# Hand-synchronised MoE MLP: finer hand-over of the late second-layer weights, and grouped output stores moved to the SP queue

A Trainium2 kernel in Tile, reviewed for correctness before it was run.

## The reference

~~~python
import numpy as np
def setup_inputs():
    n_experts, capacity, hidden, expert_hidden = 8, 256, 512, 2048
    return {
        "x": np.random.randn(n_experts, capacity, hidden).astype(np.float32),
        "w1": np.random.randn(n_experts, hidden, expert_hidden).astype(np.float32),
        "w2": np.random.randn(n_experts, expert_hidden, hidden).astype(np.float32),
        "b1": np.random.randn(n_experts, expert_hidden).astype(np.float32),
        "b2": np.random.randn(n_experts, hidden).astype(np.float32),
    }
def reference(x: np.ndarray, w1: np.ndarray, w2: np.ndarray,
              b1: np.ndarray, b2: np.ndarray) -> np.ndarray:
    h = np.matmul(x, w1) + b1[:, np.newaxis, :]
    h = np.maximum(h, 0)
    return (np.matmul(h, w2) + b2[:, np.newaxis, :]).astype(np.float32)
import numpy as _np_drawn
_drawn = setup_inputs
def setup_inputs():
    _np_drawn.random.seed(5911908)
    return _drawn()
~~~

## The kernel before

This version passed the check below.

~~~python
from contextlib import ExitStack
import concourse.bass as bass
import concourse.tile as tile
from concourse import bass_utils, mybir
from concourse._compat import with_exitstack
@with_exitstack
def kernel_body(
    ctx: ExitStack,
    tc: tile.TileContext,
    x: bass.AP,
    w1: bass.AP,
    w2: bass.AP,
    b1: bass.AP,
    b2: bass.AP,
    out: bass.AP,
):
    nc = tc.nc
    fp32 = mybir.dt.float32
    fp16 = mybir.dt.float16
    relu = mybir.ActivationFunctionType.Relu
    PE = mybir.EngineType.PE
    E, T, H = x.shape
    M = w1.shape[2]
    P = 128
    nTB = T // P
    nKC = H // P
    nJ = M // P
    half = nJ // 2
    TURN = half - 1
    B = 32
    nB = P // B
    LAG = 3
    NW = 3
    NPH = 4
    GROUPS = {0: 4, 4: 2}
    HALVED = (E - 2, E - 1)
    X_LOADS = {2: 2, 4: 4}
    group_of = {first + i: (first, n) for first, n in GROUPS.items() for i in range(n)}
    def sbuf(name, shape, dtype):
        return ctx.enter_context(nc.sbuf_tensor(name, shape, dtype))
    def sem(name):
        return ctx.enter_context(nc.semaphore(name=name))
    ones1 = sbuf("ones1", [1, P], fp16)
    warm = sbuf("warm", [1, P], fp16)
    b2_sb = sbuf("b2_sb", [1, (LAG + E) * H], fp16)
    b1_rows = sbuf("b1_rows", [E * nB, M // nB], fp32)
    b1T = sbuf("b1T", [P, nJ * B + nB - 1], fp32)
    w1_sb = sbuf("w1_sb", [P, NW * nKC * M], fp16)
    w2_sb = sbuf("w2_sb", [P, NW * nJ * H], fp16)
    xT = sbuf("xT", [P, 2 * nKC * T], fp16)
    hT = sbuf("hT", [P, (LAG + 1) * nJ * T], fp16)
    x32 = [sbuf(f"x32_{e}", [P, nTB, H], fp32) for e in range(2)]
    x16 = {}
    for e in range(2):
        x16[e] = (sbuf(f"x_{e}", [P, nTB, H], fp16), 0, nTB)
    x_group = {}
    for first, n in X_LOADS.items():
        R = n * T // P
        x_group[first] = sbuf(f"x_{first}", [P, R, H], fp16)
        for i in range(n):
            x16[first + i] = (x_group[first], i * (P // n), R)
    results = {}
    for first, n in GROUPS.items():
        t = sbuf(f"out_{first}", [P, n * nTB, H], fp32)
        for i in range(n):
            results[first + i] = t
    results[E - 2], results[E - 1] = x32
    ph = ctx.enter_context(nc.psum_tensor("ph", [P, NPH, H], fp32))
    po = ctx.enter_context(nc.psum_tensor("po", [P, 2 * nTB * H], fp32))
    landed = {}
    def load(engine, key, **kw):
        landed[key] = sem(f"d_{key}")
        engine.dma_start(**kw).then_inc(landed[key], 16)
    s_b1 = sem("b1T")
    s_xT = sem("xT")
    s_ph = sem("ph")
    s_credit = sem("ph_free")
    s_po = sem("po")
    s_out = [sem(f"out{tb}") for tb in range(nTB)]
    s_go = sem("weights")
    s_last = sem("last_stores")
    nc.vector.sem_inc(s_last, 16 * len(HALVED))
    s_first = sem("first_loads")
    def transposes(e):
        t, p0, R = x16[e]
        n = R // nTB
        if e >= 2:
            first = max(f for f in X_LOADS if f <= e)
            nc.vector.wait_ge(landed[f"x{first}"], 16)
            nc.vector.wait_ge(s_ph, nJ * (e - 1))
        mine = xT[:, e % 2 * nKC * T : (e % 2 + 1) * nKC * T].rearrange("p (kc t) -> p kc t", kc=nKC)
        last = None
        for g in range(T // R // B):
            src = t[p0 + B * g : p0 + B * (g + 1)]
            for b in range(nB):
                block = src[:, :, b * (H // nB) : (b + 1) * (H // nB)].rearrange(
                    "p (n tb) (i kc) -> p tb kc n i", tb=nTB, kc=nKC)
                dst = mine[b * B : (b + 1) * B].rearrange(
                    "p kc (tb g i n) -> p tb g kc n i", tb=nTB, i=B, n=n)
                if n == 1:
                    last = nc.vector.transpose(out=dst[:, :, g, :, 0, :], in_=block[:, :, :, 0, :])
                    continue
                for tb in range(nTB):
                    last = nc.vector.transpose(out=dst[:, tb, g], in_=block[:, tb])
        return last
    nc.vector.memset(ones1[:], 1.0)
    tc.keep_in_program_order(nc.scalar.activation(out=warm[:], in_=ones1[:], func=relu).then_inc(s_first, 1))
    tc.keep_in_program_order(nc.scalar.dma_start(
        out=b1_rows[:], in_=b1.rearrange("e (b i) -> (e b) i", b=nB)))
    for e in range(2):
        tc.keep_in_program_order(nc.sync.dma_start(
            out=x32[e][:], in_=x[e].rearrange("(p tb) h -> p tb h", tb=nTB)))
    nc.vector.tensor_copy(out=x16[0][0][:], in_=x32[0][:])
    transposes(0)
    tc.keep_in_program_order(nc.scalar.copy(out=x16[1][0][:], in_=x32[1][:]))
    section = ctx.enter_context(ExitStack())
    by_hand = section.enter_context(tc.tile_critical(
        sync_engine=mybir.EngineType.SP, no_gpsimd_drain=True))
    def load_x(first):
        n = X_LOADS[first]
        R = n * T // P
        load(nc.gpsimd, f"x{first}", out=x_group[first][:],
             in_=x[first : first + n].rearrange("e (p r) h -> (e p) r h", r=R))
    def load_w1(e):
        if e >= NW:
            nc.gpsimd.wait_ge(s_ph, nJ * (e - NW + 1))
        at = e % NW * nKC * M
        load(nc.gpsimd, f"w1_{e}",
             out=w1_sb[:, at : at + nKC * M].rearrange("p (kc m) -> p kc m", kc=nKC),
             in_=w1[e].rearrange("(p kc) m -> p kc m", kc=nKC))
    def load_w2(e):
        if e >= NW:
            nc.gpsimd.wait_ge(s_po, nTB * (e - NW + 1))
        dst = w2_sb[:, e % NW * nJ * H : (e % NW + 1) * nJ * H].rearrange("p (j h) -> p j h", j=nJ)
        src = w2[e].rearrange("(p j) h -> p j h", j=nJ)
        cuts = (0, half, nJ) if e in HALVED else (0, nJ)
        for lo, hi in zip(cuts, cuts[1:]):
            load(nc.gpsimd, f"w2_{e}_{lo}", out=dst[:, lo:hi], in_=src[:, lo:hi])
    def flush(first):
        n = GROUPS[first]
        for tb in range(nTB):
            nc.gpsimd.wait_ge(s_out[tb], first + n)
        load(nc.gpsimd, f"out{first}", in_=results[first][:],
             out=out[first : first + n].rearrange("e (p r) h -> (e p) r h", r=n * nTB))
    nc.gpsimd.wait_ge(s_first, 1)
    load_w1(0)
    load(nc.gpsimd, "b2", out=b2_sb[:, LAG * H :],
         in_=b2.rearrange("e h -> (e h)").rearrange("(o f) -> o f", o=1))
    for s in range(1, E + LAG - 1):
        if s < E:
            if s in X_LOADS:
                load_x(s)
            load_w1(s)
        if s >= LAG:
            load_w2(s - LAG)
    load_w2(E - 1)
    tc.wait_critical_data_deps()
    for first in GROUPS:
        flush(first)
    nc.vector.sem_inc(s_last, -16 * len(HALVED))
    nc.vector.sem_inc(s_xT, 1)
    for b in range(nB):
        turned = nc.vector.transpose(
            out=b1T[b * B : (b + 1) * B, nB - 1 - b : nB - 1 - b + nJ * B],
            in_=b1_rows[:].rearrange("r (i j) -> r j i", j=nJ),
        )
    turned.then_inc(s_b1, 1)
    def evict(e, tb):
        engine = nc.vector if tb else nc.scalar
        copy = nc.vector.tensor_copy if tb else nc.scalar.copy
        first, n = group_of.get(e, (e, 1))
        rows = P // n
        at = (e - first) * rows
        engine.wait_ge(s_po, nTB * e + tb + 1)
        for k in range(n):
            bank = (e % 2 * nTB + tb) * H
            last = copy(out=results[e][at : at + rows, k * nTB + tb, :],
                        in_=po[k * rows : (k + 1) * rows, bank : bank + H])
        last.then_inc(s_out[tb], 1)
    for s in range(E + LAG):
        if s + 1 < E:
            transposes(s + 1).then_inc(s_xT, 1)
        if s >= LAG:
            evict(s - LAG, 1)
    nc.scalar.wait_ge(s_b1, 1)
    for s in range(E + LAG):
        if s < E:
            split = group_of.get(s, (s, 1))[1]
            if s > LAG:
                nc.scalar.wait_ge(s_po, nTB * (s - LAG))
            for j in range(nJ):
                mine = hT[:, s % (LAG + 1) * nJ * T : (s % (LAG + 1) + 1) * nJ * T]
                bias_at = j * B + s * nB + nB - 1
                nc.scalar.wait_ge(s_ph, nJ * s + j + 1)
                nc.scalar.activation(
                    out=mine.rearrange("p (tb j k i) -> p j tb k i", tb=nTB, j=nJ, k=split)[:, j],
                    in_=ph[:, j % NPH, 0:T].rearrange("p (tb i k) -> p tb k i", tb=nTB, k=split),
                    func=relu,
                    bias=b1T[:, bias_at : bias_at + 1],
                    scale=1.0,
                ).then_inc(s_credit, 1)
        if s >= LAG:
            evict(s - LAG, 0)
    for first in GROUPS:
        nc.scalar.wait_ge(landed[f"out{first}"], 16)
    def go(key, n=1):
        nc.sync.wait_ge(landed[key], 16)
        nc.sync.sem_inc(s_go, n)
    def store(e, p0, p1, engine):
        dst = out[e].rearrange("(p r) h -> p r h", r=nTB)
        engine.dma_start(out=dst[p0:p1], in_=results[e][p0:p1]).then_inc(s_last, 16)
    for s in range(E + LAG):
        if s == 0:
            nc.sync.wait_ge(landed["b2"], 16)
        if s < E:
            nc.sync.wait_ge(s_xT, s + 1)
            go(f"w1_{s}")
        e = s - LAG
        if e >= 2:
            for tb in range(nTB):
                nc.sync.wait_ge(s_out[tb], e - 1)
        if e >= 0 and e not in HALVED:
            go(f"w2_{e}_0", 2)
        elif e == E - 2:
            go(f"w2_{e}_0")
            go(f"w2_{e}_{half}")
        elif e == E - 1:
            go(f"w2_{e}_0")
            for tb in range(nTB):
                nc.sync.wait_ge(s_out[tb], e)
            store(E - 2, 0, P, nc.sync)
            go(f"w2_{e}_{half}")
    for tb in range(nTB):
        nc.sync.wait_ge(s_out[tb], E)
    store(E - 1, 0, P, nc.sync)
    nc.tensor.sem_inc(s_credit, NPH)
    def take(s, n=1):
        nc.tensor.wait_ge(s, n).then_inc(s, -n)
    def at(value, most):
        return nc.tensor.snap(value.with_bounds(min_val=0, max_val=most))
    with nc.Fori(0, E + LAG, 1, engines=[PE]) as s:
        nc.tensor.wait_ge(s_credit, NPH)
        w_at = at(s % NW * (nKC * M), (NW - 1) * nKC * M)
        with nc.tensor.If(s < E):
            x_at = at(s % 2 * (nKC * T), nKC * T)
            take(s_go)
            with nc.Fori(w_at, w_at + nJ, half, engines=[PE]) as w_from:
                w_from = w_from.with_bounds(min_val=0, max_val=(NW - 1) * nKC * M + half)
                for j in range(half):
                    for kc in range(nKC):
                        last = nc.tensor.matmul(
                            ph[:, j % NPH, 0:T],
                            w1_sb[:, bass.ds(w_from + (kc * M + j), P, nJ)],
                            xT[:, bass.ds(x_at + kc * T, T)],
                            start=(kc == 0),
                            stop=(kc == nKC - 1),
                        )
                        if kc == 0:
                            last.wait_op(s_credit, j + 1, "sem-ge")
                    last.then_inc(s_ph, 1)
                nc.tensor.sem_inc(s_credit, -half)
        with nc.tensor.If(s >= LAG):
            h_at = at((s + 1) % (LAG + 1) * (nJ * T), LAG * nJ * T)
            bank_at = at((s + 1) % 2 * (nTB * H), nTB * H)
            banks = [po[:, bass.ds(bank_at + tb * H, H)] for tb in range(nTB)]
            def second(tb, h_from, w2_from, j, stop=False):
                return nc.tensor.matmul(
                    banks[tb],
                    hT[:, bass.ds(h_from + (tb * nJ + j) * P, P)],
                    w2_sb[:, bass.ds(w2_from + j * H, H)],
                    start=False,
                    stop=stop,
                )
            nc.tensor.wait_ge(s_go, 1)
            for tb in range(nTB):
                nc.tensor.matmul(banks[tb], ones1[:], b2_sb[:, bass.ds(s * H, H)], start=True, stop=False)
            with nc.Fori(h_at, h_at + 2 * TURN * P, TURN * P, engines=[PE]) as h_from:
                h_from = h_from.with_bounds(min_val=0, max_val=LAG * nJ * T + TURN * P)
                w2_from = at((h_from - h_at) * (H // P) + w_at, ((NW - 1) * nJ + TURN) * H)
                nc.tensor.wait_ge(s_go, 1)
                for tb in range(nTB):
                    for j in range(TURN):
                        second(tb, h_from, w2_from, j)
                nc.tensor.sem_inc(s_go, -1)
            for tb in range(nTB):
                for j in range(2 * TURN, nJ):
                    last = second(tb, h_at, w_at, j, stop=(j == nJ - 1))
                last.then_inc(s_po, 1)
    section.close()
    landing = nc.scalar.nop().wait_op(s_last, 16 * len(HALVED), "sem-ge")
    tc.add_manual_dep(landing.ins, by_hand.name, mybir.DependencyInfo(
        mybir.DependencyClass.NoSync, mybir.DependencyReason.DATA), reason="behind the section")
_INS = ['x', 'w1', 'w2', 'b1', 'b2']
_OUTS = [((8, 256, 512), 'float32')]
def kernel(**inputs):
    import numpy as _np
    import concourse.bacc as _bacc
    import concourse.tile as _tile
    from concourse import mybir as _mybir
    from concourse.bass_utils import run_bass_kernel_spmd as _run
    nc = _bacc.Bacc("TRN2", target_bir_lowering=False, num_devices=1)
    arrays, args = {}, []
    for name in _INS:
        a = _np.ascontiguousarray(inputs[name])
        if a.dtype.kind in "iu":
            a = a.astype(_np.int64)
        arrays[f"in_{name}_dram"] = a
        args.append(nc.dram_tensor(f"in_{name}_dram", a.shape, _mybir.dt.from_np(a.dtype), kind="ExternalInput").ap())
    for i, (shape, dtype) in enumerate(_OUTS):
        dt = _mybir.dt.from_np(_np.dtype(dtype))
        args.append(nc.dram_tensor(f"out_{i}_dram", shape, dt, kind="ExternalOutput").ap())
    with _tile.TileContext(nc) as tc:
        kernel_body(tc, *args)
    r = _run(nc, [arrays], core_ids=[0])
    got = tuple(r.results[0][f"out_{i}_dram"] for i in range(len(_OUTS)))
    return got[0]
~~~

## The change

The change shortens the tail of the kernel, where the second matmul waits for the last `w2` loads. The second matmul now runs as two turns of six `j` blocks plus a tail of four. Each part takes its own unit of `s_go`, and `CUTS` splits the last three experts' `w2` loads so that work starts as pieces land. The grouped stores of experts 0 to 5 leave the gpsimd queue and are issued from SP before the last weight hand-over. Their completion is counted in `s_last` together with the two late stores.

~~~diff
--- before.py
+++ after.py
@@ -25,16 +25,17 @@
     nTB = T // P
     nKC = H // P
     nJ = M // P
     half = nJ // 2
-    TURN = half - 1
+    TURN = 6
     B = 32
     nB = P // B
     LAG = 3
     NW = 3
     NPH = 4
     GROUPS = {0: 4, 4: 2}
-    HALVED = (E - 2, E - 1)
+    LATE = (E - 2, E - 1)
+    CUTS = {E - 3: (0, half, nJ), E - 2: (0, half, nJ), E - 1: (0, TURN, 2 * TURN, nJ)}
     X_LOADS = {2: 2, 4: 4}
     group_of = {first + i: (first, n) for first, n in GROUPS.items() for i in range(n)}
     def sbuf(name, shape, dtype):
         return ctx.enter_context(nc.sbuf_tensor(name, shape, dtype))
@@ -78,9 +79,10 @@
     s_po = sem("po")
     s_out = [sem(f"out{tb}") for tb in range(nTB)]
     s_go = sem("weights")
     s_last = sem("last_stores")
-    nc.vector.sem_inc(s_last, 16 * len(HALVED))
+    STORES = len(LATE) + len(GROUPS)
+    nc.vector.sem_inc(s_last, 16 * STORES)
     s_first = sem("first_loads")
     def transposes(e):
         t, p0, R = x16[e]
         n = R // nTB
@@ -132,17 +134,11 @@
         if e >= NW:
             nc.gpsimd.wait_ge(s_po, nTB * (e - NW + 1))
         dst = w2_sb[:, e % NW * nJ * H : (e % NW + 1) * nJ * H].rearrange("p (j h) -> p j h", j=nJ)
         src = w2[e].rearrange("(p j) h -> p j h", j=nJ)
-        cuts = (0, half, nJ) if e in HALVED else (0, nJ)
+        cuts = CUTS.get(e, (0, nJ))
         for lo, hi in zip(cuts, cuts[1:]):
             load(nc.gpsimd, f"w2_{e}_{lo}", out=dst[:, lo:hi], in_=src[:, lo:hi])
-    def flush(first):
-        n = GROUPS[first]
-        for tb in range(nTB):
-            nc.gpsimd.wait_ge(s_out[tb], first + n)
-        load(nc.gpsimd, f"out{first}", in_=results[first][:],
-             out=out[first : first + n].rearrange("e (p r) h -> (e p) r h", r=n * nTB))
     nc.gpsimd.wait_ge(s_first, 1)
     load_w1(0)
     load(nc.gpsimd, "b2", out=b2_sb[:, LAG * H :],
          in_=b2.rearrange("e h -> (e h)").rearrange("(o f) -> o f", o=1))
@@ -154,11 +150,9 @@
         if s >= LAG:
             load_w2(s - LAG)
     load_w2(E - 1)
     tc.wait_critical_data_deps()
-    for first in GROUPS:
-        flush(first)
-    nc.vector.sem_inc(s_last, -16 * len(HALVED))
+    nc.vector.sem_inc(s_last, -16 * STORES)
     nc.vector.sem_inc(s_xT, 1)
     for b in range(nB):
         turned = nc.vector.transpose(
             out=b1T[b * B : (b + 1) * B, nB - 1 - b : nB - 1 - b + nJ * B],
@@ -200,13 +194,16 @@
                     scale=1.0,
                 ).then_inc(s_credit, 1)
         if s >= LAG:
             evict(s - LAG, 0)
-    for first in GROUPS:
-        nc.scalar.wait_ge(landed[f"out{first}"], 16)
     def go(key, n=1):
         nc.sync.wait_ge(landed[key], 16)
         nc.sync.sem_inc(s_go, n)
+    def flush(first):
+        n = GROUPS[first]
+        nc.sync.dma_start(
+            out=out[first : first + n].rearrange("e (p r) h -> (e p) r h", r=n * nTB),
+            in_=results[first][:]).then_inc(s_last, 16)
     def store(e, p0, p1, engine):
         dst = out[e].rearrange("(p r) h -> p r h", r=nTB)
         engine.dma_start(out=dst[p0:p1], in_=results[e][p0:p1]).then_inc(s_last, 16)
     for s in range(E + LAG):
@@ -218,19 +215,18 @@
         e = s - LAG
         if e >= 2:
             for tb in range(nTB):
                 nc.sync.wait_ge(s_out[tb], e - 1)
-        if e >= 0 and e not in HALVED:
-            go(f"w2_{e}_0", 2)
-        elif e == E - 2:
-            go(f"w2_{e}_0")
-            go(f"w2_{e}_{half}")
-        elif e == E - 1:
-            go(f"w2_{e}_0")
-            for tb in range(nTB):
-                nc.sync.wait_ge(s_out[tb], e)
-            store(E - 2, 0, P, nc.sync)
-            go(f"w2_{e}_{half}")
+        if e >= 0:
+            starts = CUTS.get(e, (0, nJ))[:-1]
+            for piece, lo in enumerate(starts):
+                if e == E - 1 and lo == starts[-1]:
+                    for first in GROUPS:
+                        flush(first)
+                    for tb in range(nTB):
+                        nc.sync.wait_ge(s_out[tb], e)
+                    store(E - 2, 0, P, nc.sync)
+                go(f"w2_{e}_{lo}", 3 - piece if lo == starts[-1] else 1)
     for tb in range(nTB):
         nc.sync.wait_ge(s_out[tb], E)
     store(E - 1, 0, P, nc.sync)
     nc.tensor.sem_inc(s_credit, NPH)
@@ -281,14 +277,15 @@
                 for tb in range(nTB):
                     for j in range(TURN):
                         second(tb, h_from, w2_from, j)
                 nc.tensor.sem_inc(s_go, -1)
+            take(s_go)
             for tb in range(nTB):
                 for j in range(2 * TURN, nJ):
                     last = second(tb, h_at, w_at, j, stop=(j == nJ - 1))
                 last.then_inc(s_po, 1)
     section.close()
-    landing = nc.scalar.nop().wait_op(s_last, 16 * len(HALVED), "sem-ge")
+    landing = nc.scalar.nop().wait_op(s_last, 16 * STORES, "sem-ge")
     tc.add_manual_dep(landing.ins, by_hand.name, mybir.DependencyInfo(
         mybir.DependencyClass.NoSync, mybir.DependencyReason.DATA), reason="behind the section")
 _INS = ['x', 'w1', 'w2', 'b1', 'b2']
 _OUTS = [((8, 256, 512), 'float32')]
~~~

## The check

The check is the build for the chip, then a run in the instruction-level simulator with its race detector on. The run must end, and the outputs must be finite and agree with the reference within bounds. The ways it can end:

A. it passes
B. a data race: two accesses to the same memory (SBUF, PSUM or DRAM) that nothing orders, a PSUM bank conflict among them
C. a semaphore race: a wait that different increments can meet, or an increment or clear that is not ordered with a wait and can change what the wait sees
D. deadlock or hang: instructions wait on each other for ever, whether the build finds the cycle, the simulator stops, or the run times out
E. NaN or inf turns up in an output or on the way
F. wrong values: finite, but they differ from the reference by more than the check allows
G. a read of memory that was never written or still holds another tile's data, or an access out of bounds
H. the build refuses the kernel: no space, an operand or instruction that the hardware rules do not allow, or a check of the builder such as low-precision accumulation
I. the chip stops the program with an error

## The review, before the run

**`s_go` counts.** Per expert, PE takes one unit for `w1`, one per turn of the two-trip `Fori`, and one in the new `take(s_go)`, so three for `w2`.
- SP gives `3 - piece if lo == starts[-1] else 1`. Uncut experts get 3, experts 5 and 6 get 1+2, and expert 7 gets 1+1+1.
- The totals are 8 + 24 = 32 on both sides.
- Only SP increments and only PE decrements, in the same order (`w1_s`, then `w2_{s-3}`). If SP runs ahead, no wait is met by the wrong unit.

**Pieces against reads of `w2_sb`.** The turns read j 0–5 and 6–11; the tail reads 12–15.
- Experts 5 and 6 are cut at 8. Turn one needs only the first piece. Turn two's unit arrives with the second piece, and so does the tail's.
- Expert 7 is cut at 6 and 12, exactly the turn borders.
- `load_w2` and `go` build their keys from the same `CUTS`, so `w2_7_0`, `w2_7_6` and `w2_7_12` all exist. Each load has its own semaphore and SP waits for the full 16.

**Reuse of `w2_sb`.** gpsimd waits `s_po` at `nTB * (e - NW + 1)`, which is 10 for expert 7, so expert 4 has finished in slot 1. The increment sits on the tail's last matmul of each `tb`, after every earlier read.

**Indices.** `TURN * P` is 768, and 768 × 4 = 3072 = 6 × 512, so the hT and `w2` offsets advance together.
- The largest `hT` end in the turns is 12288 + 768 + 21·128 + 128 = 15872, within 16384.
- The largest `w2` end in the turns is 19456 + 3072 = 22528, within 24576.
- The declared bounds scale with `TURN`. The `w1` loop uses `half` and is untouched.

**PSUM `po`.** Every j from 0 to 15 is visited once per `tb`. The bias matmul opens each bank with `start=True`, and the rest accumulate.
- The Trainium skill's PSUM page warns of two open groups in one bank and quadrant. Here each `tb` has its own bank and parity follows the expert.
- Reuse still waits on `nc.sync.wait_ge(s_out[tb], e - 1)` before the first `go` of that expert.
- `ph` and its credits are unchanged.

**Moved flushes.** The explicit waits inside `flush` are gone, so the ordering must come from SP.
- They run at e = 7, after SP has waited `s_out[tb] >= 6` for both `tb`. The groups need 4 and 6, so both are covered.
- Each increment follows the last of an eviction's copies on an in-order engine, as before.
- The store of expert 6 still waits for 7. The four DRAM destinations are disjoint.
- These are fp32 to fp32 plain copies over 128 partitions. The Trainium skill's DMA page allows those on the SP queue; a cast would not be.

**`s_last`.** `STORES` is 4. The vector engine adds 64 before the section and removes 64 inside it; four DMAs add 16 each, and the nop waits for 64. A full total cannot be met early.
- The removal precedes the transposes that raise `s_b1`, which Scalar waits for, so the nop cannot see the old 64.
- It also precedes the `s_xT` increment that SP waits for before any store.
- Scalar's old waits on `landed["out…"]` are therefore replaced completely.

**Deadlock.** SP blocks at `s_out >= 7` before the last unit. That needs eviction of expert 6, hence PE's trip 9, whose three units SP gave one trip earlier. PE does not need expert 7's last unit to finish trip 9. gpsimd's last load needs only expert 4. No cycle exists.

**Names and space.** Every use of `HALVED` is replaced. Two output semaphores go and two `w2` semaphores come. SBUF is unchanged.

**Numerics.** fp16 operands and accumulation order over j are as before.

**Least trusted.** The moved flushes and the enlarged `s_last` total deserve the least trust, because their safety rests on a wait written several lines earlier and on a section boundary. gpsimd also has no work left after `tc.wait_critical_data_deps()`, but all its loads are awaited elsewhere.

Chances: A 89%, B 3%, C 3%, D 2%, E 0.3%, F 0.7%, G 0.5%, H 1%, I 0.5%.

Forecast: A.

## The result

The version passed the check. It also gave the right result on a Trainium2 chip.

## Why

**The unit count of `s_go` balances.** In each trip with `s < E`, PE takes one unit for `w1`. In each trip with `s >= LAG`, it takes one in each of the two turns and one at the new `take(s_go)` before the tail. Over eight experts that makes 8 + 24 = 32.

SP gives the same number through `go(f"w2_{e}_{lo}", 3 - piece if lo == starts[-1] else 1)`. Uncut experts get 3, experts 5 and 6 get 1 + 2, and expert 7 gets 1 + 1 + 1. SP gives and PE takes in one fixed order, so PE's n-th take cannot pass before SP has given its n-th unit.

The wait in front of the bias matmuls takes nothing. It is still met only by a `w2` unit of the current expert, because all earlier units, that trip's `w1` unit included, have been taken by then.

Two slips were close. With the larger give but no `take(s_go)`, one unit per expert would be left over and later waits would pass early. With the new take and the old give of 2, PE would run short and finally hang. Neither was run.

**Each part reads only pieces already handed over.** The turns read j 0–5 and 6–11, and the tail reads 12–15. Expert 7 is cut at `(0, TURN, 2 * TURN, nJ)`, exactly these borders.

Experts 5 and 6 are cut at 8, inside the second turn. Their second unit comes only with the second piece, since the expression gives 2 there. Giving 2 with the first piece and 1 with the last would keep the total, yet let turn two read j 8–11 before they land. That was not run.

**The index arithmetic follows `TURN`.** The `hT` step is 768 columns. `(h_from - h_at) * (H // P)` turns it into 3072, which is six `w2` blocks of 512. The tail starts at `2 * TURN`, so every j is added once per `tb`. The tail's last read for the highest slot ends at 16384 + 8192 = 24576, exactly the width of `w2_sb`.

**The moved stores are ordered by a wait outside `flush`.** At e = 7, SP runs `nc.sync.wait_ge(s_out[tb], e - 1)` for both `tb`, a threshold of 6. The groups cover experts 0–3 and 4–5 and need 4 and 6. Issued in the same way at e = 6, the second group would stand behind a threshold of only 5 and could read expert 5's result before its eviction. That was not run.

**`s_last` changed in all its places together.** `STORES` is 4. It sets the initial 64, the removal of 64 and the final `wait_op`. Four DMAs add 16 each, so 64 needs all four complete.

Had only the removal stayed at 32, the semaphore would start the stores at 32, and the closing nop would pass after two stores' worth of increments. That was not run. The removal comes before Vector's `s_b1` increment, which Scalar waits for, so the nop cannot meet the initial 64.

**There is no cycle at the tail.** In code order at e = 7, SP gives two units, flushes, waits for `s_out` of 7, stores expert 6, and then gives the last unit. The wait needs the eviction of expert 6. PE finishes expert 6 in the trip with s = 9, on units SP gave at its own s = 9. PE's wait for expert 7's last unit comes later.

**Not settled.** No run with a part left out is shown, so the slips above are reasoned from the code. No timing is shown, so whether the change is faster is open.

## On a chip

A simulator pass does not show every order in which DMAs can finish on a chip: the Trainium skill's page "DMA: Bandwidth & Descriptors" says completion is not first-in first-out per issuing engine and that a partial count does not tell which bytes have landed. The kernel's code waits for the full 16 per `w2` piece and the full 64 on `s_last`, so these waits do not depend on that order. The one right result on the chip agrees, though it cannot rule out a rare interleaving.

## The review in hindsight

The forecast was right. Two steps decided it: "The totals are 8 + 24 = 32 on both sides", and the check of j ranges against pieces, above all that for experts 5 and 6 "Turn two's unit arrives with the second piece". The first closes the hang from too few units and the surplus unit; the second closes the early read that a correct total alone would not exclude.

The review also found the order of the moved flushes in SP's earlier wait, and followed the 64 of `s_last` through all its places.

One gap is real but small. The `s_go` section lists the units taken and passes over `nc.tensor.wait_ge(s_go, 1)` before the bias matmuls, which takes none. The paragraph on `po` leans on that wait, since it keeps the bias from overwriting a bank that is not yet evicted. It holds because every earlier unit has been taken by then.

## What to carry to other kernels

When work is split into more parts under a counting semaphore, check two things apart: that the gives and takes balance over the whole run, and that each unit comes after all the data its part reads, above all where a load border falls inside a part. When a store moves to another queue and its own waits go, find the wait on the new queue that covers it and compare the threshold with what the store needs. When several DMAs share a completion semaphore, wait for the full sum and change every place that uses the total together.
